# A change to a kernel

A Trainium2 kernel in Tile. Each change is traced through the code before it is run; then its result is given, and at the end why.

## The inputs

From the reference program:

~~~python
D_MODEL = 1024
BATCH = 1
SEQ = 256
DEPTH = 2
N_MIXERS = 2
N_EVEN = (DEPTH + 1) // 2
N_ODD = DEPTH // 2
ALPHA = (2.0 * DEPTH) ** 0.25
BETA_INIT = (8.0 * DEPTH) ** -0.25
LN_EPS = 1e-5
GDN_K_HEADS = 4
GDN_V_HEADS = 8
GDN_HEAD_K = 128
GDN_HEAD_V = 128
GDN_KDIM = GDN_K_HEADS * GDN_HEAD_K
GDN_VDIM = GDN_V_HEADS * GDN_HEAD_V
GDN_CONV = 4
GDN_CHUNK = 64
GDN_QKV = 2 * GDN_KDIM + GDN_VDIM
GDN_IN = GDN_QKV + GDN_VDIM + 2 * GDN_V_HEADS
GDN_EPS = 1e-6
SWA_Q_HEADS = 16
SWA_KV_HEADS = 2
SWA_GROUP = SWA_Q_HEADS // SWA_KV_HEADS
SWA_HEAD_DIM = 64
SWA_WINDOW = 128
SWA_BLOCK = 128
SWA_QDIM = SWA_Q_HEADS * SWA_HEAD_DIM
SWA_KVDIM = SWA_KV_HEADS * SWA_HEAD_DIM
SWA_IN = SWA_QDIM + 2 * SWA_KVDIM
REL_BUCKETS = 32
REL_MAX_DIST = 128
FFN_DIM = 2816
N_EXPERTS = 8
TOP_K = 2
EXPERT_DIM = 3584
N_HEADS = 8
HEAD_DIM = 128
ATTN_WIDTH = N_HEADS * HEAD_DIM
IDX_HEADS = 16
IDX_DIM = 64
TOPK_MAX = 256
Q_BLOCK = 128
D_RNN = 1408
RNN_BLOCKS = 16
CONV_WIDTH = 4
LRU_C = 8.0
def setup_inputs(seed=0):
    out = dict(first_inputs(seed))
    for name, value in second_inputs(seed + 1).items():
        if name != "x":
            out[name + "_2"] = value
    return out
def setup_inputs(seed=0):
    import zlib
    import numpy as np
    out = dict(_drawn_inputs(seed))
    spreads = {}
    factors = {'a_norm_w': 4.74,
     'b_b_in': 3.161,
     'b_sinks': 3.87,
     'norm_g_2': 3.681,
     'conv_b_2': 3.017,
     'b_rg_2': 8.0,
     'b_ig_2': 8.0,
     'final_g_2': 2.776}
    for name, (base, spread) in spreads.items():
        noise = np.random.default_rng([zlib.crc32(name.encode()), seed]).standard_normal(out[name].shape)
        drawn = base * np.exp(spread * noise) if base else spread * noise
        out[name] = __import__('jax').numpy.asarray(drawn.astype(out[name].dtype))
    for name, factor in factors.items():
        out[name] = (out[name] * factor).astype(out[name].dtype)
    return out
~~~

## The kernel

This version passes the check below. Parts that the changes do not touch are left out, as marked.

~~~python
import math
from contextlib import ExitStack
from itertools import chain, islice
import numpy as np
import concourse.bass as bass
import concourse.bacc as bacc
import concourse.tile as tile
from concourse import mybir
from concourse.masks import make_identity
from concourse.bass_utils import run_bass_kernel_spmd
F32 = mybir.dt.float32
F32R = mybir.dt.float32r
# ... lines 13 to 17 left out
P = 128
T = 256
D = 1024
KB = D // P
ALPHA = 4.0 ** 0.25
NEG = -1.0e30
RAWN = 2048
def dram(ap, offset, dims):
    return bass.AP(tensor=ap.tensor, offset=ap.offset + offset, ap=dims)
# ... lines 27 to 33 stand in the diff
    def __init__(self, ctx, tc, I):
        self.ctx, self.tc, self.nc, self.I = ctx, tc, tc.nc, I
        nc = self.nc
        pool = lambda name, **k: ctx.enter_context(tc.tile_pool(name=name, **k))
        self.const = pool("const", bufs=1)
        self.keep = pool("keep", bufs=1)
        self.small = pool("small", bufs=4)
        self.dpool = pool("dscr", bufs=1, space=bass.MemoryType.DRAM)
# ... lines 42 to 48 stand in the diff
        c = self.const
        self.ident = c.tile([P, P], F32, name="ident")
        make_identity(nc, self.ident)
        self.identR = c.tile([P, P], F32R, name="identR")
        nc.vector.tensor_copy(self.identR, self.ident)
        self.identH = c.tile([P, P], F16, name="identH")
        nc.vector.tensor_copy(self.identH, self.ident)
        self.mhalf = c.tile([P, 1], F32, name="mhalf")
# ... lines 57 to 59 left out
    def open_stream(self, raw, hil, spl=1024):
        cx = ExitStack()
        self.RAW, self.HIL, self.SPLN = raw, hil, spl
        self.stream = cx.enter_context(self.tc.tile_pool(name="stream", bufs=1, side="right", reuse_waits="tile"))
        return cx
# ... lines 65 to 68 left out
        return self.stream.tile([P, RAWN], F32, name="raw", bufs=self.RAW)
    def open_more(self, n):
        self.more, self.loads = n, -1
        self.morep = self.morecx.enter_context(self.tc.tile_pool(name="more", bufs=1, side="right", reuse_waits="tile"))
# ... lines 73 to 75 left out
    def load(self, src, nk, n):
        v = self.raw()[:, : nk * n].rearrange("p (k n) -> p k n", k=nk)
        self.nc.sync.dma_start(v, src.rearrange("(k p) n -> p k n", p=P))
        return v
    def split(self, raw, nk, n, p=P):
        nc = self.nc
        hi = self.stream.tile([P, self.SPLN], F32R, name="whi", bufs=self.HIL)
# ... lines 83 to 85 left out
        self.behind(nc.scalar.copy(hv, raw), self.fence_act)
        i = nc.vector.tensor_tensor(lv, raw, hv.bitcast(F32), op=ALU.subtract)
        self.behind(i, self.fence)
        return hv, lv
    def behind(self, i, other):
        if other is not None:
# ... lines 92 to 102 left out
    def lead(it, n):
        got = []
        for x in it:
            got.append(x)
            if len(got) > n:
                yield got.pop(0)
        yield from got
    def ahead(self, W, c0, n, m, kb=KB):
        key = (W.tensor.name, W.offset, c0)
        got, it = self.pre.setdefault(key, ([], None))
        if it is None:
            it = self.pieces(self.rows(W, c0, n), kb, n)
            self.pre[key] = (got, it)
        got += [next(it) for _ in range(m)]
    def wpieces(self, W, c0, n, kb):
        got, it = self.pre.pop((W.tensor.name, W.offset, c0), ((), None))
        return chain(got, it or self.pieces(self.rows(W, c0, n), kb, n))
    def pieces(self, src, kb, n):
        rk, sk = min(8, RAWN // n), min(8, self.SPLN // n)
        for k0 in range(0, kb, rk):
            nk = min(rk, kb - k0)
            raw = self.load(src(k0, nk), nk, n)
            for j in range(0, nk, sk):
                m = min(sk, nk - j)
                h, l = self.split(raw[:, j:j + m], m, n)
                yield k0 + j, m, h, l
    def rows(self, W, c0, n):
        return lambda k0, nk: W[k0 * P:(k0 + nk) * P, c0:c0 + n]
    def mm3(self, out, lh, ll, rh, rl, start, stop):
        mm = self.nc.tensor.matmul
        mm(out, lh, rh, start=start, stop=False, skip_group_check=True)
        mm(out, lh, rl, start=False, stop=False, skip_group_check=True)
        mm(out, ll, rh, start=False, stop=stop, skip_group_check=True)
    def psw(self):
        return self.pw.tile([P, 512], F32, name="w")
    def psa(self):
        return self.pa.tile([P, 512], F32, name="a")
    def later(self, gen):
        self.queue.append(gen)
# ... lines 142 to 151 left out
        while self.queue and (gen is None or gen in self.queue):
# ... lines 153 to 156 left out
    def all(*gens):
        for gen in gens:
            for _ in gen:
                pass
    @staticmethod
    def weave(a, b, first=0):
        yield from islice(b, first)
        for _ in a:
# ... lines 165 to 168 left out
    def side_step(self):
        self.owed += 1
        if self.side and self.owed >= self.SIDE:
            self.owed = 0
            if next(self.side, "end") == "end":
                self.side = None
    def finish_side(self):
        if self.side:
            for _ in self.side:
                pass
            self.side = None
    def proj_ct(self, *a, **k):
        for _ in self.ct(*a, **k):
            pass
    def proj_tok(self, *a, **k):
        for _ in self.tok(*a, **k):
            pass
    def ct(self, W, c0, ncols, x, evac, kb=KB):
        xh, xl = x
        nb = (ncols + P - 1) // P
        banks = [self.psw() for _ in range((nb + 1) // 2)]
        for k0, nk, h, l in self.wpieces(W, c0, ncols, kb):
            for b in range(nb):
                m = min(P, ncols - b * P)
                o = banks[b // 2][:m, (b % 2) * T:(b % 2) * T + T]
                for k in range(nk):
                    s = slice(b * P, b * P + m)
                    self.mm3(o, h[:, k, s], l[:, k, s], xh[:, k0 + k], xl[:, k0 + k],
                             start=(k0 + k == 0 and b % 2 == 0), stop=(k0 + k == kb - 1))
                yield
        for i, bank in enumerate(banks):
            n = min(2, nb - 2 * i)
            evac(2 * i, n, bank[:, : n * T].rearrange("p (b t) -> p b t", b=n))
    def tok(self, W, c0, ncols, x, evac, kb=KB):
        xh, xl = x
        banks = [self.psw(), self.psw()]
        for k0, nk, h, l in self.wpieces(W, c0, ncols, kb):
            for tb in range(2):
                s = slice(tb * P, tb * P + P)
                for k in range(nk):
                    self.mm3(banks[tb][:, :ncols], xh[:, k0 + k, s], xl[:, k0 + k, s], h[:, k], l[:, k],
                             start=(k0 + k == 0), stop=(k0 + k == kb - 1))
                    yield
        for tb in range(2):
            evac(tb, banks[tb][:, :ncols])
    def tok_first(self, W, c0, ncols, x, evac):
        xh, xl = x
        banks = [self.psw(), self.psw()]
        got = list(self.wpieces(W, c0, ncols, KB))
        for i in range(0, len(got), 2):
            for tb in range(2):
                s = slice(tb * P, tb * P + P)
                for k0, nk, h, l in got[i:i + 2]:
                    for k in range(nk):
                        self.mm3(banks[tb][:, :ncols], xh[:, k0 + k, s], xl[:, k0 + k, s], h[:, k], l[:, k],
                                 start=(k0 + k == 0), stop=(k0 + k == KB - 1))
        for tb in range(2):
            evac(tb, banks[tb][:, :ncols])
    def proj_out(self, W, kb, x, ps=None):
        xh, xl = x
        ps = ps or self.psa
        acc = [[ps() for _ in range(2)] for _ in range(2)]
        def run(piece, tb, cols=(0, 1)):
            k0, nk, h, l = piece
            s = slice(tb * P, tb * P + P)
            for k in range(nk):
                for c in cols:
                    cs = slice(c * 512, c * 512 + 512)
                    self.mm3(acc[tb][c], xh[:, k0 + k, s], xl[:, k0 + k, s], h[:, k, cs], l[:, k, cs],
                             start=(k0 + k == 0), stop=(k0 + k == kb - 1))
        tail = []
        for piece in self.pieces(self.rows(W, 0, D), kb, D):
            run(piece, 0)
            if piece[0] >= kb - (self.HIL - 1) * (self.SPLN // D):
                tail.append(piece)
# ... lines 244 to 251 left out
        return acc
    def to_xT(self, src, xT, tb):
        for half in range(2):
            i = self.to_xT_half(src[:, half * 512:half * 512 + 512], xT, tb, half)
        return i
    def to_xT_half(self, src, xT, tb, half):
        nc = self.nc
        xh, xl = xT
        s = slice(tb * P, tb * P + P)
        p = self.psa()
        for j in range(4):
            nc.tensor.transpose(p[:, j * P:(j + 1) * P], src[:, j * P:(j + 1) * P], self.ident)
        pv = p.rearrange("p (k t) -> p k t", k=4)
        hs = xh[:, half * 4:half * 4 + 4, s]
        self.last_act = nc.scalar.copy(hs, pv)
# ... lines 267 to 274 stand in the diff
        return t
    def ln_pool(self):
        self.lncx = ExitStack()
        self.lnp = self.lncx.enter_context(self.tc.tile_pool(name="lnp", bufs=1))
    def ln_params(self, i, j):
        self.gb = [self.bcast_row(self.I[n][i, j], D, n, self.lnp) for n in ("ln_g", "ln_b")]
    def layer_norm(self, acc, xt, want_T=True):
        nc = self.nc
# ... lines 283 to 288 stand in the diff
            r = xn[:, tb]
            st = self.small.tile([P, 2, 6], F32, name="lnst")
            for c, cs in enumerate(half):
                if not in_place:
                    nc.vector.scalar_tensor_tensor(r[:, cs], xt[:, tb, cs], ALPHA, acc[tb][c], op0=ALU.mult, op1=ALU.add)
                nc.vector.bn_stats(st[:, c], r[:, cs])
            ag = self.small.tile([P, 2], F32, name="lnag")
# ... lines 296 to 299 left out
            for c, cs in enumerate(half):
                nc.vector.scalar_tensor_tensor(r[:, cs], r[:, cs], ag[:, 0:1], G[:, cs], op0=ALU.subtract, op1=ALU.mult)
            for c, cs in enumerate(half):
                last = nc.vector.scalar_tensor_tensor(r[:, cs], r[:, cs], ve[:, 1:2], Bb[:, cs], op0=ALU.mult, op1=ALU.add)
        if want_T:
            for tb in range(2):
                for c, cs in enumerate(half):
                    self.fence = self.to_xT_half(xn[:, tb, cs], xT, tb, c)
                    self.behind(self.fence, last)
        if not in_place:
            self.lncx.close()
        return xn, xT
    def gdn(self, xT):
        nc, I, tc = self.nc, self.I, self.tc
        v = nc.vector
        W = I["a_w_in"][0]
        xh, xl = xT
        N = T + P
        mm = lambda o, a, b, st=True, sp=True: nc.tensor.matmul(o, a, b, start=st, stop=sp, skip_group_check=True)
        flat = lambda t: t.rearrange("p a b -> p (a b)")
        four = lambda t: t.rearrange("p (a b) -> p a b", a=4)
        with ExitStack() as cx:
            g = cx.enter_context(self.tc.tile_pool(name="gdn", bufs=1))
            sm = cx.enter_context(self.tc.tile_pool(name="gdns", bufs=2))
# ... lines 324 to 328 left out
            nc.scalar.dma_start(par[:64], dram(I["a_conv_w"], 0, [[P, 64], [1, P]]))
            pp = self.psa()
            nc.tensor.transpose(pp[:, :64], par[:64], self.ident[:64, :64])
            cw = g.tile([P, 4, 16], F32, name="cw")
            v.tensor_copy(flat(cw), pp[:, :64])
            al = self.bcast_row(I["a_a_log"], 8, "al", g)
            dtb = self.bcast_row(I["a_dt_bias"], 8, "dtb", g)
            nw = self.bcast_row(I["a_norm_w"], P, "nw", g)
# ... lines 337 to 354 left out
            cols = {"k0": 512, "v0": 1024, "v1": 1536, "z0": 2048, "z1": 2560, "q0": 0}
            pieces = self.lead(chain(*(self.pieces(self.rows(W, cols[o], 512), KB, 512) for o in ("k0",) + self.ORD)), self.LEAD)
# ... lines 357 to 361 left out
            def post_step():
                if post and next(post[0], "end") == "end":
                    post.pop(0)
            def ct(after):
                banks = [self.psw(), self.psw()]
                for k0, nk, h, l in islice(pieces, KB // 2):
                    for b in range(4):
                        for k in range(nk):
                            c = slice(b * P, b * P + P)
                            self.mm3(banks[b // 2][:, (b % 2) * T:(b % 2) * T + T], h[:, k, c], l[:, k, c],
                                     xh[:, k0 + k], xl[:, k0 + k], start=(k0 + k == 0 and b % 2 == 0), stop=(k0 + k == KB - 1))
                        yield
                drain()
                post.append(after(banks))
            def tok(after):
                banks = [self.psw(), self.psw()]
                for k0, nk, h, l in islice(pieces, KB // 2):
                    for tb in range(2):
                        s = slice(tb * P, tb * P + P)
                        for k in range(nk):
                            self.mm3(banks[tb], xh[:, k0 + k, s], xl[:, k0 + k, s], h[:, k], l[:, k],
                                     start=(k0 + k == 0), stop=(k0 + k == KB - 1))
# ... lines 384 to 441 left out
            G, nG, GA, GP = (g.tile([P, 2, 8], F32, name=n) for n in ("G", "nG", "GA", "GP"))
# ... lines 443 to 570 left out
            take = ct(lambda banks: banks)
# ... lines 572 to 590 left out
            gb = g.tile([P, 2, 16], F32, name="gb")
# ... lines 592 to 602 left out
            for lg in range(7):
# ... lines 604 to 608 left out
                sel = nc.gpsimd.affine_select
# ... lines 610 to 614 left out
            owed, rate = 0.0, self.S0
# ... lines 616 to 625 left out
            def newton(gi):
# ... lines 627 to 637 left out
                for it in range(2):
# ... lines 639 to 641 left out
                    E = sm.tile([P, 4, P], F16, name="E", tag="As", bufs=6)
# ... lines 643 to 699 left out
            def run(*gens):
                gens = list(gens)
                owed = 0.0
# ... lines 703 to 736 left out
    def prepare(self):
        nc, I, v = self.nc, self.I, self.nc.vector
# ... lines 739 to 741 left out
        with ExitStack() as cx:
# ... lines 743 to 763 left out
            self.before = c.tile([P, 8, 8], F32, name="before")
            nc.gpsimd.affine_select(self.before, one[:, :64].rearrange("p (a b) -> p a b", a=8), pattern=[[1, 8], [-1, 8]],
                                    compare_op=ALU.is_gt, fill=0.0, base=0, channel_multiplier=0)
            self.slots = c.tile([P, P], F32, name="slots")
            nc.gpsimd.iota(self.slots, pattern=[[1, P]], base=0, channel_multiplier=0, allow_small_or_imprecise_dtypes=True)
            self.b2_par = []
            for l in range(2):
# ... lines 771 to 775 left out
                pc = c.tile([P, 55], F32, name=f"pc{l}")
# ... lines 777 to 795 left out
        nc, I = self.nc, self.I
# ... lines 797 to 829 left out
    def swa(self, xT, scratch):
        nc, I = self.nc, self.I
        W = I["b_w_in"][0]
        N = 384
        with ExitStack() as cx:
            g = cx.enter_context(self.tc.tile_pool(name="swa", bufs=1))
            sm = cx.enter_context(self.tc.tile_pool(name="swas", bufs=3))
# ... lines 837 to 840 left out
            def evkv(b0, n, p):
# ... lines 842 to 847 left out
                pv = self.psa()
# ... lines 849 to 862 left out
            for nb in range(2):
                w = P if nb == 0 else T
                j0 = P if nb == 0 else 0
                for a in range(0, 16, 4):
# ... lines 867 to 873 left out
                    sc = sm.tile([P, 4, w], F32, name="sc")
# ... lines 875 to 892 left out
                    for jb in range(w // P):
                        pt = self.psa()
# ... lines 895 to 901 left out
                    pv = po[0:64].rearrange("p (a b t) -> p a b t", a=2, b=2)
                    for i in range(2):
                        hi = oT[0][64 * i:64 * i + 64, a // 2:a // 2 + 2, nb * P:nb * P + P]
                        lo = oT[1][64 * i:64 * i + 64, a // 2:a // 2 + 2, nb * P:nb * P + P]
                        nc.scalar.copy(hi, pv[:, :, i])
                        nc.vector.tensor_tensor(lo, pv[:, :, i], hi.bitcast(F32), op=ALU.subtract)
        self.ln_pool()
        self.ln_params(1, 0)
        return self.proj_out(I["b_w_out"][0], KB, oT)
    def route(self, xT):
# ... lines 912 to 914 left out
        mm = lambda o, a, b, st, sp: nc.tensor.matmul(o, a, b, start=st, stop=sp, skip_group_check=True)
        pl = self.psa()
        for k in range(KB):
            self.mm3(pl[:8, :T], self.rt[0][:, k], self.rt[1][:, k], xT[0][:, k], xT[1][:, k], start=(k == 0), stop=(k == KB - 1))
        lt = g.tile([8, T], F32, name="lt")
        v.tensor_copy(lt, pl[:8, :T])
        pt = self.psa()
        for tb in range(2):
            nc.tensor.transpose(pt[:, tb * 8:tb * 8 + 8], lt[:, tb * P:tb * P + P], self.ident[:8, :8])
        lg = g.tile([P, 2, 8], F32, name="lg")
        v.tensor_copy(lg.rearrange("p a b -> p (a b)"), pt[:, :16])
# ... lines 926 to 929 left out
        v.tensor_tensor(eq, a, b, op=ALU.is_equal)
# ... lines 931 to 937 left out
        sel = g.tile([P, 2, 8], F32, name="sel")
        v.tensor_scalar(sel, rank, 2.0, None, op0=ALU.is_lt)
# ... lines 940 to 944 left out
        pos = g.tile([P, 2, 8], F32, name="pos")
        v.tensor_copy(pos.rearrange("p a b -> p (a b)"), pp[:, 0:16])
        mxc = g.tile([P, 1], F32, name="mxc")
        v.tensor_reduce(mxc, pp[:, 16:24], axis=AX.X, op=ALU.max)
        return lg, rank, sel, pos, mxc
    def gates(self, lg, rank, sel, mxc):
# ... lines 951 to 953 left out
        most = g.tile([P, 1], I32, name="most")
        v.tensor_copy(most, mxc)
        first = g.tile([P, 2, 8], F32, name="first")
        v.tensor_scalar(first, rank, 1.0, None, op0=ALU.is_lt)
# ... lines 958 to 960 left out
        v.tensor_tensor(w, sel, first, op=ALU.subtract)
        v.tensor_tensor(w, w, lg, op=ALU.mult)
        v.tensor_reduce(top[:, :, 1], w, axis=AX.X, op=ALU.add)
        v.tensor_tensor(top[:, :, 1], top[:, :, 1], top[:, :, 0], op=ALU.subtract)
# ... lines 965 to 968 left out
        gates = g.tile([P, 2, 8], F32, name="gates")
        for tb in range(2):
            v.tensor_scalar(w[:, tb], sel[:, tb], top[:, tb, 1:2], None, op0=ALU.mult)
            v.tensor_tensor(top[:, tb, 0:1], top[:, tb, 0:1], top[:, tb, 1:2], op=ALU.subtract)
            v.scalar_tensor_tensor(gates[:, tb], first[:, tb], top[:, tb, 0:1], w[:, tb], op0=ALU.mult, op1=ALU.add)
        return gates, most
    def moe(self, xt, xT):
        nc, I = self.nc, self.I
        E, F = 8, 3584
        cx = ExitStack()
        if not self.more:
            self.open_more(self.MORE)
        self.moep = g = cx.enter_context(self.tc.tile_pool(name="moe", bufs=1))
        wg, wu, wd = I["moe_w_gate"][0], I["moe_w_up"][0], I["moe_w_down"][0]
        bank = [self.psw(), self.psw()]
        def dense():
            for k0, nk, h, l in self.wpieces(wg[0], 0, 512, KB):
                for tb in range(2):
                    for k in range(nk):
                        s = slice(tb * P, tb * P + P)
                        self.mm3(bank[tb], xT[0][:, k0 + k, s], xT[1][:, k0 + k, s], h[:, k], l[:, k],
                                 start=(k0 + k == 0), stop=(k0 + k == KB - 1))
                    yield
        first = dense()
        for _ in range(self.GA):
            next(first)
        lg, rank, sel, pos, mxc = self.route(xT)
        self.all(first)
# ... lines 997 to 1022 stand in the diff
                if beside and next(beside[0], "end") == "end":
                    beside.pop(0)
            def down(c, hh, hl):
                for k0, nk, h, l in wsrc(wd, (c * 512, c * 512 + 512), (0, D)):
                    for k in range(k0, k0 + nk):
                        for o in range(2):
                            cs = slice(o * 512, o * 512 + 512)
                            self.mm3(bank[o], hh[:, k], hl[:, k], h[:, k - k0, cs], l[:, k - k0, cs],
                                     start=(c == 0 and k == 0), stop=(c == nc_ - 1 and k == 3))
                        aside()
            prev = None
            for c in range(nc_):
                banks = []
                for W in (wg, wu):
# ... lines 1037 to 1048 stand in the diff
                    banks.append(b)
# ... lines 1050 to 1055 stand in the diff
                for j in range(4):
                    nc.tensor.transpose(p[:, j * P:j * P + P], s[:, j * P:j * P + P], self.ident)
                hh = g.tile([P, 4, P], F32R, name="hTh", tag="hTh", bufs=3)
                hl = g.tile([P, 4, P], F32R, name="hTl", tag="hTl", bufs=3)
                pv = p.rearrange("p (a b) -> p a b", a=4)
                nc.scalar.copy(hh, pv)
                nc.vector.tensor_tensor(hl, pv, hh.bitcast(F32), op=ALU.subtract)
                prev = (c, hh, hl)
            down(*prev)
# ... lines 1065 to 1071 stand in the diff
                for c in range(2):
                    yh, yl = (g.tile([P, 512], F32R, name=n, tag=n, bufs=3) for n in ("hTh", "hTl"))
                    nc.scalar.copy(yh, bank[c])
                    nc.vector.tensor_tensor(yl, bank[c], yh.bitcast(F32), op=ALU.subtract)
                    ys.append((yh, yl))
                    yield
                for tb in range(2):
                    for c in range(2):
                        cs = slice(c * 512, c * 512 + 512)
                        z = self.psa()
                        nc.tensor.matmul(z, pmT[:, tb], ys[c][0], start=True, stop=False)
                        nc.tensor.matmul(z, pmT[:, tb], ys[c][1], start=False, stop=True)
                        nc.vector.scalar_tensor_tensor(acc[:, tb, cs], z, gate(tb), acc[:, tb, cs], op0=ALU.mult, op1=ALU.add)
                        yield
            return add()
        def source(e):
            def src(W, r, c):
# ... lines 1089 to 1113 stand in the diff
        with self.tc.If(n > P):
            tab = g.tile([P, E, 2, 3], F32, name="tab")
            for tb in range(2):
                nc.vector.tensor_scalar(tab[:, :, tb, 0], pos[:, tb], -float(P), None, op0=ALU.add)
                nc.vector.tensor_copy(tab[:, :, tb, 1], sel[:, tb])
# ... lines 1119 to 1133 stand in the diff
        self.C128, self.S128, self.C64, self.S64 = (c.tile([P, T], F32, name=n) for n in ("C128", "S128", "C64", "S64"))
        with ExitStack() as cx:
            t = cx.enter_context(self.tc.tile_pool(name="rope", bufs=1))
            row = t.tile([1, 2, P], F32, name="row")
            inv = np.power(np.float32(10000.0), -np.arange(0, 128, 2, dtype=np.float32) / np.float32(128))
            for i in range(64):
                nc.gpsimd.memset(row[0:1, 0, i:i + 1], float(inv[i]))
            nc.vector.tensor_copy(row[0:1, 0, 64:128], row[0:1, 0, 0:64])
# ... lines 1142 to 1146 left out
            for i in range(2):
                nc.tensor.matmul(p[:, i:i + 1], row[0:1, i], one, start=(i == 0), stop=True, skip_group_check=True)
# ... lines 1149 to 1151 left out
            nc.scalar.dma_start(pi, dram(I["positions_2"], 0, [[0, P], [1, T]]))
# ... lines 1153 to 1159 left out
            for i, (C, S) in enumerate(((self.C128, self.S128), (self.C64, self.S64))):
# ... lines 1161 to 1165 left out
                v.tensor_scalar(k, k, magic, None, op0=ALU.subtract)
# ... lines 1167 to 1170 left out
                for j in range(P // h):
                    r = slice(j * h, j * h + h)
# ... lines 1173 to 1178 left out
    def idx_ahead(self, l):
# ... lines 1180 to 1182 left out
        self.ahead(self.I["w_in_2"][l], 2 * D, 512, 2)
    def rope(self, dst, p, n, C, S, h, sm, rows=P):
# ... lines 1185 to 1187 left out
        nc.vector.tensor_tensor(dst, p, b(C, slice(0, rows)), op=ALU.mult)
        for j in range(rows // h):
            o = slice(j * h, j * h + h)
            i = slice((j ^ 1) * h, (j ^ 1) * h + h)
            nc.vector.tensor_tensor(t[o, :n], p[i], b(S, o), op=ALU.mult)
        nc.gpsimd.tensor_tensor(dst, dst, t[:rows, :n], op=ALU.add)
    def rms(self, x, acc, G, pool, last=False):
        nc, v = self.nc, self.nc.vector
        xT = None if last else self.new_xT()
        for tb in range(2):
            o = pool.tile([P, D], F32, name="rmo", bufs=2)
            ss = self.small.tile([P, 4], F32, name="rms")
            for c in range(2):
                cs = slice(c * 512, c * 512 + 512)
                if acc is not None:
                    v.tensor_tensor(x[:, tb, cs], x[:, tb, cs], acc[tb][c], op=ALU.add)
                nc.scalar.activation(o[:, cs], x[:, tb, cs], AF.Square, accum_out=ss[:, c:c + 1])
            v.tensor_tensor(ss[:, 2:3], ss[:, 0:1], ss[:, 1:2], op=ALU.add)
            v.tensor_scalar(ss[:, 2:3], ss[:, 2:3], 1.0 / D, 1e-6, op0=ALU.mult, op1=ALU.add)
            nc.gpsimd.tensor_tensor(ss[:, 3:4], ss[:, 2:3], self.mhalf, op=ALU.pow)
            for c in range(2):
                cs = slice(c * 512, c * 512 + 512)
                v.scalar_tensor_tensor(o[:, cs], x[:, tb, cs], ss[:, 3:4], G[:, cs], op0=ALU.mult, op1=ALU.mult)
                if last:
                    nc.sync.dma_start(self.out[0, tb * P:tb * P + P, cs], o[:, cs])
# ... lines 1213 to 1222 stand in the diff
            o = o2[:, tb]
            s6 = self.small.tile([P, 2, 6], F32, name="lnst")
            for c, cs in enumerate(half):
                v.bn_stats(s6[:, c], x[:, tb, cs])
            a = self.small.tile([P, 2], F32, name="lnag")
            v.bn_aggr(a, s6)
            e = self.small.tile([P, 2], F32, name="lnve")
            v.tensor_scalar(e[:, 0:1], a[:, 1:2], 1e-5, None, op0=ALU.add)
            nc.gpsimd.tensor_tensor(e[:, 1:2], e[:, 0:1], self.mhalf, op=ALU.pow)
            q = self.small.tile([P, 4], F32, name="rms")
            for cs in half:
                v.scalar_tensor_tensor(x[:, tb, cs], x[:, tb, cs], a[:, 0:1], G[:, cs], op0=ALU.subtract, op1=ALU.mult)
            for c, cs in enumerate(half):
                v.scalar_tensor_tensor(x[:, tb, cs], x[:, tb, cs], e[:, 1:2], B[:, cs], op0=ALU.mult, op1=ALU.add)
                nc.scalar.activation(o[:, cs], x[:, tb, cs], AF.Square, accum_out=q[:, c:c + 1])
            v.tensor_tensor(q[:, 2:3], q[:, 0:1], q[:, 1:2], op=ALU.add)
            v.tensor_scalar(q[:, 2:3], q[:, 2:3], 1.0 / D, 1e-6, op0=ALU.mult, op1=ALU.add)
            nc.gpsimd.tensor_tensor(q[:, 3:4], q[:, 2:3], self.mhalf, op=ALU.pow)
            for c, cs in enumerate(half):
                v.scalar_tensor_tensor(o[:, cs], x[:, tb, cs], q[:, 3:4], G2[:, cs], op0=ALU.mult, op1=ALU.mult)
                self.fence = self.to_xT_half(o[:, cs], xT, tb, c)
        return xT
# ... lines 1245 to 1249 left out
    def layer2(self, l, x, xT, g_next):
        nc, I, v = self.nc, self.I, self.nc.vector
        W = I["w_in_2"][l]
        NB = 11
        mm = lambda o, a, b, st=True, sp=True: nc.tensor.matmul(o, a, b, start=st, stop=sp, skip_group_check=True)
        cx = ExitStack()
        g = cx.enter_context(self.tc.tile_pool(name=f"b2{l}", bufs=1))
        sm = cx.enter_context(self.tc.tile_pool(name=f"b2s{l}", bufs=2))
        self.b2_consts(g)
        xh, xl = xT
        vv = self.new_x()
        def evv(half):
            return lambda tb, p: nc.scalar.copy(vv[:, tb, half * 512:half * 512 + 512], p)
        self.tok_first(W, 2 * D, 512, xT, evv(0))
        h, lo = self.idx_w
        bk = self.psw()
        for k in range(KB):
            self.mm3(bk[:80, :T], h[:, k], lo[:, k], xh[:, k], xl[:, k], start=(k == 0), stop=(k == KB - 1))
        iwT = sm.tile([P, T], F32, name="iwT", tag="t2", bufs=3)
        nc.scalar.mul(iwT[64:80], bk[64:80, :T], 1.0 / 32)
        ik = g.tile([P, 1, T], F32, name="ik")
        self.rope(ik[0:64], bk[0:64, :T].rearrange("p (b t) -> p b t", b=1), 1, self.C64, self.S64, 32, sm, 64)
        nc.scalar.copy(ik[64:128], ik[0:64])
        iw = g.tile([P, 2, 16], F32, name="iw")
        bw = self.psa()
        for tb in range(2):
            nc.tensor.transpose(bw[:, tb * 16:tb * 16 + 16], iwT[64:80, tb * P:tb * P + P], self.ident[64:80, 64:80])
# ... lines 1277 to 1282 left out
        pc, pb, sp2, sp4 = self.b2_par[l]
        xc = g.tile([P, NB, T], F32, name="xc", tag="X11")
        scr = [self.dpool.tile([NB * P, T], F32, name=f"scr{l}{i}") for i in range(3)]
        by128 = lambda t: t.rearrange("(b p) t -> p b t", p=P)
        by88 = lambda t: t.rearrange("(n p) t -> p n t", p=88)
        def evxr(b0, n, p, base=0):
            for j in range(n):
                b = base + b0 + j
                t = xc[:, b]
                nc.scalar.activation(t, p[:, j], AF.Identity, scale=pc[:, 33 + b:34 + b], bias=pc[:, 44 + b:45 + b])
                for s in range(1, 4):
                    q = (3 - s) * 11 + b
                    v.scalar_tensor_tensor(t[:, s:], p[:, j, :T - s], pc[:, q:q + 1], t[:, s:], op0=ALU.mult, op1=ALU.add)
            bs = slice(base + b0, base + b0 + n)
            nc.sync.dma_start(by128(scr[0])[:, bs], xc[:, bs])
        def gates(half, th, tl):
            ns = slice(8 * half, 8 * half + 8)
# ... lines 1300 to 1302 left out
            for n in ("w_rg_2", "w_ig_2"):
                raw = self.raw()[:88, :8 * 88].rearrange("p (k n) -> p k n", k=8)
                nc.sync.dma_start(raw, I[n][l, ns].rearrange("n i o -> i n o"))
                ws.append(self.split(raw, 8, 88, 88))
            yield
            for j in range(0, 8, 4):
                js = slice(j, j + 4)
                nc.scalar.copy(xh88[:88, js], xl88[:88, js])
                lo88 = xl88[:88, js].bitcast(F32R)
                nc.gpsimd.tensor_tensor(lo88, xl88[:88, js], xh88[:88, js].bitcast(F32), op=ALU.subtract)
            for i, (wh, wl) in enumerate(ws):
                for j in range(0, 8, 2):
                    bank = self.psw()
                    for b in range(2):
                        self.mm3(bank[:88, b * T:b * T + T], wh[:, j + b], wl[:, j + b], xh88[:88, j + b],
# ... lines 1318 to 1367 left out
        def project_qkv():
            for name, tag, c0 in (("qT", "Q11", 0), ("kT", "K11", D)):
                dst = qkv[name] = g.tile([P, 8, T], F32, name=name, tag=tag)
# ... lines 1371 to 1378 left out
        for tb in range(2):
            w = P if tb == 0 else T
            sc = g.tile([P, w], F32, name=f"sc{tb}")
# ... lines 1382 to 1440 left out
        for tb in range(2):
            w = P if tb == 0 else T
            nj = w // P
            q0 = slice(tb * P, tb * P + P)
            for a in range(0, 8, 4):
                po = self.psa()
                for a2 in (a, a + 2):
# ... lines 1448 to 1451 left out
                    sc = sm.tile([P, 2, w], F32, name="at", tag="sc", bufs=3)
                    v.scalar_tensor_tensor(sc, ps[:, :2 * w].rearrange("p (a k) -> p a k", a=2), 128.0 ** -0.5,
                                           selb[tb][:, None, :].to_broadcast([P, 2, w]), op0=ALU.mult, op1=ALU.add)
                    mx = sm.tile([P, 2], F32, name="amx")
                    v.tensor_reduce(mx, sc, axis=AX.X, op=ALU.max)
                    v.tensor_scalar(mx, mx, -1.0, None, op0=ALU.mult)
                    su = sm.tile([P, 2], F32, name="asu")
                    for i in range(2):
                        nc.scalar.activation(sc[:, i], sc[:, i], AF.Exp, bias=mx[:, i:i + 1], accum_out=su[:, i:i + 1])
                    v.reciprocal(su, su)
                    for i in range(2):
                        v.tensor_scalar(sc[:, i], sc[:, i], su[:, i:i + 1], None, op0=ALU.mult)
                    self.step(4)
                    pt = self.psa()
                    for i in range(2):
                        for jb in range(nj):
                            nc.tensor.transpose(pt[:, (i * nj + jb) * P:(i * nj + jb + 1) * P], sc[:, i, jb * P:jb * P + P], self.ident)
                    pT = sm.tile([P, 2, nj, P], F32, name="apT")
                    nc.scalar.copy(pT.rearrange("p a b c -> p (a b c)"), pt[:, :2 * w])
# ... lines 1471 to 1481 left out
        for a in range(0, 8, 2):
            nc.scalar.copy(yah[:, a:a + 2], ga[:, a:a + 2])
            nc.gpsimd.tensor_tensor(yal[:, a:a + 2], ga[:, a:a + 2], yah[:, a:a + 2].bitcast(F32), op=ALU.subtract)
        self.finish()
        mgT = self.new_xT()
        for half in range(2):
            def evya(b0, n, p, half=half):
                bs = slice(half * 4 + b0, half * 4 + b0 + n)
# ... lines 1490 to 1493 left out
                v.scalar_tensor_tensor(mgT[1][:, bs], y, 0.5, mgT[0][:, bs].bitcast(F32), op0=ALU.mult, op1=ALU.subtract)
            self.proj_ct(I["w_out_attn_2"][l], 512 * half, 512, (yah, yal), evya)
        cx.close()
        with ExitStack() as cx:
            lp = cx.enter_context(self.tc.tile_pool(name=f"rms{l}", bufs=1))
            G = self.bcast_row(g_next, D, "rg", lp)
            acc = self.proj_out(I["w_o_2"][l], KB, mgT)
            if l == 0:
                self.idx_ahead(1)
            return self.rms(x, acc, G, lp, last=(l == 1))
    def ffn(self, xT):
        nc, I = self.nc, self.I
# ... lines 1506 to 1508 left out
        cx = ExitStack()
        self.ln_pool()
        f = cx.enter_context(self.tc.tile_pool(name="ffn", bufs=1))
# ... lines 1512 to 1514 left out
        while c0 < Fd:
# ... lines 1516 to 1523 left out
            def evu(b0, nb, p, c0=c0):
# ... lines 1525 to 1527 left out
                nc.scalar.copy(hh[:, b:b + nb], s[:, :nb])
                nc.vector.tensor_tensor(hl[:, b:b + nb], s[:, :nb], hh[:, b:b + nb].bitcast(F32), op=ALU.subtract)
            self.proj_ct(wg, c0, n, xT, evg)
            self.proj_ct(wu, c0, n, xT, evu)
            c0 += n
        self.ln_params(0, 1)
        acc = self.proj_out(wd, nf, (hh, hl))
        cx.close()
        return acc, relrow
def body(ctx, tc, I, out, upto=99, only2=False, start=1):
# ... lines 1538 to 1543 stand in the diff
        nc.sync.dma_start(out.rearrange("b (t p) d -> p (b t) d", p=P), x)
    if only2:
        net.tables = ctx.enter_context(tc.tile_pool(name="tables", bufs=1, side="right"))
        net.prepare()
        st = net.open_stream(3, 6)
        net.idx_ahead(0)
    else:
        st = net.open_stream(3, 6)
        xT = net.new_xT()
        for tb in range(2):
            net.fence = net.to_xT(xt[:, tb], xT, tb)
        net.fence_act = net.last_act
        if start == 1:
            acc = net.gdn(xT)
        st.close()
        net.tables = ctx.enter_context(tc.tile_pool(name="tables", bufs=1, side="right"))
        st = net.open_stream(7, 3, 2048)
        if start == 1:
            net.ahead(I["ffn_w_gate"][0], 0, 512, 1)
            xt, xT = net.layer_norm(acc, xt)
        if upto > 1 and start <= 2:
            acc, relrow = net.ffn(xT)
            net.ahead(I["b_w_in"][0], 1024, 256, 1)
            xt, xT = net.layer_norm(acc, xt)
        if start > 2:
            relrow = net.prepare()
        if upto > 2 and start <= 3:
            acc = net.swa(xT, relrow)
            net.open_more(net.MORE)
            net.ahead(I["moe_w_gate"][0, 0], 0, 512, 1)
# ... lines 1574 to 1589 stand in the diff
            st = net.open_stream(3, 6)
        if upto < 5:
            done(xt)
            return st.close()
    net.out = out
    if only2:
      with tc.tile_pool(name="rms_in", bufs=1) as lp:
        xT = net.rms(xt, None, net.bcast_row(I["norm_g_2"][0], D, "rg", lp), lp)
    net.layer2(1, xt, net.layer2(0, xt, xT, I["norm_g_2"][1]), I["final_g_2"])
    st.close()
_INS = ["x", "a_w_in", "a_conv_w", "a_a_log", "a_dt_bias", "a_norm_w", "a_w_out", "b_w_in", "b_b_in", "b_sinks",
        "b_w_out", "rel_bias", "ffn_w_gate", "ffn_w_up", "ffn_w_down", "moe_router", "moe_w_gate", "moe_w_up",
        "moe_w_down", "ln_g", "ln_b", "positions_2", "norm_g_2", "w_in_2", "conv_w_2", "conv_b_2", "w_rg_2", "b_rg_2",
        "w_ig_2", "b_ig_2", "lru_lambda_2", "w_out_attn_2", "w_out_rnn_2", "w_o_2", "final_g_2"]
def kernel(**inputs):
    nc = bacc.Bacc("TRN2", target_bir_lowering=False, num_devices=1)
    arrays, I = {}, {}
    for name in _INS:
        a = np.ascontiguousarray(inputs[name])
        arrays[f"in_{name}"] = a
        I[name] = nc.dram_tensor(f"in_{name}", a.shape, mybir.dt.from_np(a.dtype), kind="ExternalInput").ap()
    out = nc.dram_tensor("out_x", (1, T, D), F32, kind="ExternalOutput").ap()
# ... lines 1612 to 1615 left out
~~~

## The check

Each version is built for the chip and then run in the instruction-level simulator with its race detector on. The run must end, and the outputs must be finite and agree with the reference within bounds. A version can fail by a data race, a semaphore race, a deadlock, NaN or inf, wrong values, a read of memory that it has not written, or a refusal by the build. The simulator fills memory that was never written with NaN and refuses most reads of bytes that still belong to an earlier tile. Tile gives a tile its slot at its first write; tiles of one tag take their slots in the order in which the code first writes them, while other ready work may be reordered; a deadlock over slots is found when the kernel is built. The race detector takes semaphore waits and drains, with what follows from them, as order. Queue order serves between TensorE's matmuls and transposes, except in the row-tile case below; on another engine it does not order a compute instruction's write after an earlier compute instruction's read, whatever the distance. It also counts as data races, when nothing orders them, two engines on one PSUM bank and 32-partition quadrant, reads included; two matmuls from different row tiles of one tiling mode into one bank and quadrant; and two Pool instructions in which different Q7 cores both read or both write the same 16 partitions, the cores being counted from each operand's start partition. A wait on an engine's compute instruction covers its earlier compute instructions. Most reads of SBUF or PSUM bytes last written under another tensor's name are refused, padding included.

## Change 1, to the kernel above

~~~diff
--- before.py
+++ after.py
@@ -27,7 +27,7 @@
 class Net:
     FB = 4
     SIDE = 12
-    MORE = 5
+    MORE = 4
     GA = 2
     ORDERED = (mybir.EngineType.PE,)
     S0, S1, S2, DV, DEP, LEAD, SL, SL2, ORD = 1.5, 0.75, 0.75, 0, 2, 2, 7, 2, ('v0', 'v1', 'q0', 'z0', 'z1')
@@ -42,7 +42,7 @@
         self.pw = pool("pw", bufs=4, space=bass.MemoryType.PSUM)
         self.pa = pool("pa", bufs=4, space=bass.MemoryType.PSUM)
         self.queue = []
-        self.side, self.owed = None, 0
+        self.side, self.owed, self.live = None, 0, 0
         self.pre = {}
         self.more, self.loads, self.morecx = 0, 0, ExitStack()
         self.fence = self.fence_act = None
@@ -267,8 +267,8 @@
         return nc.vector.tensor_tensor(xl[:, half * 4:half * 4 + 4, s], pv, hs.bitcast(F32), op=ALU.subtract)
     def new_xT(self):
         return (self.keep.tile([P, KB, T], F32R, name="xTh"), self.keep.tile([P, KB, T], F32R, name="xTl"))
-    def new_x(self):
-        return self.keep.tile([P, 2, D], F32, name="xt", bufs=2)
+    def new_x(self, dt=F32):
+        return self.keep.tile([P, 2, D], dt, name=f"xt{1 - self.live}")
     def bcast_row(self, src_ap, n, name, pool=None, bufs=None):
         t = (pool or self.keep).tile([P, n], F32, name=name, **({"bufs": bufs} if bufs else {}))
         self.nc.sync.dma_start(t, dram(src_ap, 0, [[0, P], [1, n]]))
@@ -283,6 +283,7 @@
         G, Bb = self.gb
         in_place = acc is None
         xn = xt if in_place else self.new_x()
+        self.live ^= not in_place
         xT = self.new_xT() if want_T else None
         half = [slice(c * 512, c * 512 + 512) for c in range(2)]
         for tb in range(2):
@@ -997,26 +998,43 @@
         gd = [g.tile([P, 512], F32, name="gd", tag=n, bufs=3) for n in ("hTh", "hTl")]
         for tb in range(2):
             (nc.scalar.copy if tb else nc.vector.tensor_copy)(gd[tb], bank[tb])
-        gT = [self.keep.tile([P, 2, KB, P], F32R, name=n, tag=t) for n, t in (("gh", "xTh"), ("gl", "xTl"))]
-        def gather(e, col, out):
-            pm = g.tile([P, 2, P], F32, name="pm", bufs=3)
-            for tb in range(2):
-                pc, sc = col(tb)
-                i = nc.vector.tensor_scalar(pm[:, tb], self.slots, pc, sc, op0=ALU.is_equal, op1=ALU.mult)
-            gh, gl = (t[:, e % 2] for t in gT)
-            out[:] = pm, gh, gl
-            yield i
+        gh = self.keep.tile([P, KB, 2, P], F32R, name="gh", tag="xTh")
+        gl = g.tile([P, KB, 2, P], F32R, name="gl")
+        xtok = []
+        def select(cols):
+            pm = g.tile([P, 2, 2, P], F32R, name="pm", bufs=2)
+            for e, col in enumerate(cols):
+                for tb in range(2):
+                    pc, sc = col(tb)
+                    i = nc.vector.tensor_scalar(pm[:, tb, e], self.slots, pc, sc, op0=ALU.is_equal, op1=ALU.mult)
+            return pm, i
+        def gather_one(pm, e, x):
             for k0 in range(0, KB, 4):
                 p = self.psa()
                 for k in range(4):
                     for tb in range(2):
-                        nc.tensor.matmul(p[:, k * P:k * P + P], xt[:, tb, (k0 + k) * P:(k0 + k + 1) * P], pm[:, tb],
+                        nc.tensor.matmul(p[:, k * P:k * P + P], x[:, tb, (k0 + k) * P:(k0 + k + 1) * P], pm[:, tb, e].bitcast(F32),
                                          start=(k == 0 and tb == 0), stop=(tb == 1), skip_group_check=True)
-                pv = p.rearrange("p (k s) -> p k s", k=4)
-                nc.scalar.copy(gh[:, k0:k0 + 4], pv)
-                nc.vector.tensor_tensor(gl[:, k0:k0 + 4], pv, gh[:, k0:k0 + 4].bitcast(F32), op=ALU.subtract)
+                pv, ks = p.rearrange("p (k s) -> p k s", k=4), slice(k0, k0 + 4)
+                nc.scalar.copy(gh[:, ks, e], pv)
+                nc.vector.tensor_tensor(gl[:, ks, e], pv, gh[:, ks, e].bitcast(F32), op=ALU.subtract)
                 yield
-        def expert(wsrc, pm, gh, gl, gate, beside, first=None):
+        def gather_two(pm):
+            for k0 in range(0, KB, 2):
+                for src, dst in zip(xtok, (gh, gl)):
+                    p = self.psa()
+                    for k in range(2):
+                        for tb in range(2):
+                            nc.tensor.matmul(p[:, k * T:k * T + T], src[:, tb, (k0 + k) * P:(k0 + k + 1) * P],
+                                             pm[:, tb].rearrange("p a b -> p (a b)"),
+                                             start=(k == 0 and tb == 0), stop=(tb == 1), skip_group_check=True)
+                    dv, pv = dst[:, k0:k0 + 2].rearrange("p k e s -> p k (e s)"), p.rearrange("p (k s) -> p k s", k=2)
+                    if dst is gh:
+                        nc.scalar.copy(dv, pv)
+                    else:
+                        nc.vector.tensor_copy(dv, pv)
+                    yield
+        def expert(wsrc, pm, e, gate, beside, then, first=None):
             bank = [self.psa(), self.psa()]
             nc_ = F // 512
             def aside():
@@ -1037,12 +1055,12 @@
                     b = self.psw()
                     if c == 0 and W is wg and first:
                         for tb in range(2):
-                            nc.tensor.matmul(b, pm[:, tb], first[tb], start=(tb == 0), stop=(tb == 1), skip_group_check=True)
+                            nc.tensor.matmul(b, pm[:, tb, e].bitcast(F32), first[tb], start=(tb == 0), stop=(tb == 1), skip_group_check=True)
                         banks.append(b)
                         continue
                     for k0, nk, h, l in wsrc(W, (0, D), (c * 512, 512)):
                         for k in range(nk):
-                            self.mm3(b, gh[:, k0 + k], gl[:, k0 + k], h[:, k], l[:, k],
+                            self.mm3(b, gh[:, k0 + k, e], gl[:, k0 + k, e], h[:, k], l[:, k],
                                      start=(k0 + k == 0), stop=(k0 + k == KB - 1))
                         aside()
                         aside()
@@ -1050,6 +1068,8 @@
                 s = g.tile([P, 512], F32, name="s")
                 nc.scalar.activation(s, banks[0], AF.Silu)
                 nc.vector.tensor_tensor(s, s, banks[1], op=ALU.mult)
+                if c == nc_ - 1:
+                    then()
                 if prev:
                     down(*prev)
                 p = self.psa()
@@ -1065,7 +1085,7 @@
             def add():
                 pt = self.psa()
                 for tb in range(2):
-                    nc.tensor.transpose(pt[:, tb * P:tb * P + P], pm[:, tb], self.ident)
+                    nc.tensor.transpose(pt[:, tb * P:tb * P + P], pm[:, tb, e].bitcast(F32), self.ident)
                 pmT = g.tile([P, 2, P], F32R, name="pmT", bufs=2)
                 nc.scalar.copy(pmT.rearrange("p a b -> p (a b)"), pt[:, :T])
                 ys = []
@@ -1089,25 +1109,46 @@
                 W, kb = W[e, r[0]:r[1]], (r[1] - r[0]) // P
                 return self.wpieces(W, c[0], c[1], kb)
             return src
-        got = [[] for _ in range(E)]
-        take = [gather(e, lambda tb, e=e: (pos[:, tb, e:e + 1], sel[:, tb, e:e + 1]), got[e]) for e in range(E)]
-        self.fence = next(take[0])
-        self.all(take[0])
+        cols = [lambda tb, e=e: (pos[:, tb, e:e + 1], sel[:, tb, e:e + 1]) for e in range(E)]
+        pm, self.fence = select(cols[:2])
+        self.all(gather_one(pm, 0, xt))
+        xscr = self.dpool.tile([T, D], F32, name="xscr")
+        nc.scalar.dma_start(xscr.rearrange("(t p) d -> p t d", p=P), xt)
         gates, most = self.gates(lg, rank, sel, mxc)
-        acc = self.new_x()
-        for tb in range(2):
-            nc.scalar.mul(acc[:, tb], xt[:, tb], ALPHA)
-        beside = []
+        def tokens():
+            xtok[:] = [self.new_x(F32R), self.keep.tile([P, 2, D], F32R, name="xtokl", tag="xTl")]
+            for tb in range(2):
+                nc.scalar.copy(xtok[0][:, tb], xt[:, tb])
+                yield
+                nc.vector.tensor_tensor(xtok[1][:, tb], xt[:, tb], xtok[0][:, tb].bitcast(F32), op=ALU.subtract)
+                yield
+                nc.scalar.mul(xt[:, tb], xt[:, tb], ALPHA)
+                yield
+        def load_gb():
+            gb.append(self.new_x())
+            for i in range(2):
+                nc.sync.dma_start(gb[0][:, i], dram(I["ln_b" if i else "ln_g"][1, 1], 0, [[0, P], [1, D]]))
+            yield
+        acc, gb = xt, []
+        beside = [gather_one(pm, 1, xt), tokens()]
+        nxt = []
         for e in range(E):
-            beside += take[e + 1:e + 2]
-            add = expert(source(e), *got[e], lambda tb, e=e: gates[:, tb, e:e + 1], beside, gd if e == 0 else None)
+            def then():
+                if e % 2 == 1 and e < E - 1:
+                    nxt[:] = [select(cols[e + 1:e + 3])[0]]
+                    beside.append(gather_two(nxt[0]))
+                    if e == E - 3:
+                        beside.append(load_gb())
+            add = expert(source(e), pm, e % 2, lambda tb, e=e: gates[:, tb, e:e + 1], beside, then, gd if e == 0 else None)
             self.all(*beside)
             beside[:] = [add]
+            if e % 2 == 1 and nxt:
+                pm = nxt.pop()
         self.all(add)
         self.fence = None
-        self.overflow(gather, expert, pos, sel, gates, most)
-        return acc, cx
-    def overflow(self, gather, expert, pos, sel, gates, most):
+        self.overflow(xscr, select, gather_one, expert, pos, sel, gates, most)
+        return acc, gb[0], cx
+    def overflow(self, xscr, select, gather, expert, pos, sel, gates, most):
         nc, I, g = self.nc, self.I, self.moep
         E = 8
         n = nc.values_load(most[0:1, 0:1], min_val=0, max_val=T)
@@ -1119,15 +1160,17 @@
                 nc.vector.tensor_copy(tab[:, :, tb, 2], gates[:, tb])
             scr = self.dpool.tile([E, P, 6], F32, name="moetab")
             nc.sync.dma_start(scr.rearrange("e p c -> p e c"), tab.rearrange("p e a b -> p e (a b)"))
+            x = self.keep.tile([P, 2, D], F32, name="xo", tag="xTl")
+            nc.sync.dma_start(x, xscr.rearrange("(t p) d -> p t d", p=P))
             with self.tc.For_i(0, E, 1) as i:
                 cur = g.tile([P, 2, 3], F32, name="cols")
                 nc.sync.dma_start(cur.rearrange("p a b -> p (a b)"), scr[bass.ds(i, 1)].rearrange("o p c -> p (o c)"))
-                got = []
-                self.all(gather(0, lambda tb: (cur[:, tb, 0:1], cur[:, tb, 1:2]), got))
+                pm, _ = select([lambda tb: (cur[:, tb, 0:1], cur[:, tb, 1:2])])
+                self.all(gather(pm, 0, x))
                 def dyn(W, r, c):
                     return self.pieces(lambda k0, nk: W[bass.ds(i, 1), r[0] + k0 * P:r[0] + (k0 + nk) * P, c[0]:c[0] + c[1]]
                                        .rearrange("o k n -> (o k) n"), (r[1] - r[0]) // P, c[1])
-                self.all(expert(dyn, *got, lambda tb: cur[:, tb, 2:3], []))
+                self.all(expert(dyn, pm, 0, lambda tb: cur[:, tb, 2:3], [], lambda: None))
     def rope_tables(self):
         nc, I = self.nc, self.I
         c = self.tables
@@ -1213,10 +1256,10 @@
                 else:
                     self.to_xT_half(o[:, cs], xT, tb, c)
         return xT
-    def norm_in(self, x, GB, pool):
+    def norm_in(self, x, gb, G2, pool):
         nc, v = self.nc, self.nc.vector
         xT = self.new_xT()
-        G, B, G2 = GB
+        G, B = gb[:, 0], gb[:, 1]
         half = [slice(c * 512, c * 512 + 512) for c in range(2)]
         o2 = pool.tile([P, 2, D], F32, name="o2")
         for tb in range(2):
@@ -1538,6 +1581,7 @@
     nc = tc.nc
     net = Net(ctx, tc, I)
     xt = net.new_x()
+    net.live = 1
     for tb in range(2):
         nc.sync.dma_start(xt[:, tb], I["x"][0, tb * P:tb * P + P])
     def done(x):
@@ -1574,16 +1618,15 @@
             xt, xT = net.layer_norm(acc, xt)
             net.ahead(I["moe_w_gate"][0, 0], 0, 512, 1)
         if upto > 3:
-            acc, cx = net.moe(xt, xT)
+            acc, gb, cx = net.moe(xt, xT)
             net.close_more()
             lp = cx.enter_context(tc.tile_pool(name="lnp", bufs=1))
             st.close()
             st = net.open_stream(3, 6)
             if upto > 4:
                 net.idx_ahead(0)
-            GB = [net.bcast_row(I[n][1, 1], D, n, lp) for n in ("ln_g", "ln_b")]
-            GB.append(net.bcast_row(I["norm_g_2"][0], D, "rg", lp))
-            xt, xT = acc, net.norm_in(acc, GB, lp)
+            G2 = net.bcast_row(I["norm_g_2"][0], D, "rg", lp)
+            xt, xT = acc, net.norm_in(acc, gb, G2, lp)
             cx.close()
         else:
             st.close()
~~~

### Trace

1. Hunks in order.
   - `MORE` 5→4: one fewer 8 KiB `raw` slot in pool "more".
   - `live` is added, and `new_x` gives a single-slot tile `xt0` or `xt1` with an optional dtype.
   - `layer_norm` flips `live`.
   - `moe`: `gh` on tag xTh, `gl` in pool "moe", `pm` [P,2,2,P] F32R with 2 slots; new `select`, `gather_one`, `gather_two`; `expert` takes `e` and `then`.
   - `add` transposes `pm[:, tb, e]`.
   - The main loop works in pairs, with `xscr` in DRAM, `tokens` and `load_gb`; `acc` is `xt`.
   - `overflow` reloads `x` from `xscr` on tag xTl.
   - `norm_in` takes `gb` and `G2`; `body` sets `net.live = 1`.

2. Does `new_x` ever hand out the slot of a live tile? The first call with live 0 gives `xt1`, then live=1. The GDN norm writes `xt0` (live 0), the FFN norm `xt1` (live 1), the SWA norm `xt0` (live 0). In each, `xn` and `xt` differ. In `moe`, `xt` is `xt0`, so `new_x(F32R)` is `xt1`, whose previous holder was last read in the SWA norm. `load_gb` takes `xt1` again, and `layer2`'s `vv` takes `xt1` after `norm_in` has read `gb`. `x` stays in `xt0` through both `layer2` calls. `self.live ^= not in_place` on 0 or 1 stays an integer. Every reuse follows its last reader in traced order, so no slot cycle arises.

3. Do `gh` and `xtokl` collide with xT? `gh` on xTh is 8·2·128·4 = 8192 B, equal to [P,8,256]. Its first write is in `gather_one(pm, 0, xt)`, after `self.all(first)` and `route`, the last readers of xT. `xtokl` on xTl is 2·1024·4 = 8192 B and is first written in `tokens`. Tag order is xT lo, `xtokl`, `xo`, then `norm_in`'s lo. Closed.

4. Space during `moe`: "more" loses 8 KiB; "moe" gains `gl` at 8 KiB, and `pm` goes from 3·1 KiB to 2·2 KiB. Net growth is 1 KiB. `keep` is unchanged. The later "lnp" pool loses two 4 KiB rows. The total depends on left-out tiles and cannot be formed.

5. `gather_one`, e=0: for k0=0 four 128-column groups fill one bank, with `start` only on k=0, tb=0. The Trainium skill's PSUM page says that this clears the whole bank's bits, so the other groups' first matmuls overwrite and tb=1 adds. `pm[:, tb, 0]` and `pm[:, tb, 1]` are both written by `select(cols[:2])`. The operands are F32 against F32 after the bitcast. ScalarE copies hi, then VectorE reads the same bank only once hi exists, so the two readers are ordered.

6. `gather_two`: for k0=0, k=0 and 1 fill columns 0–255 and 256–511. The moving operand `pm[:, tb]` is 256 wide, e then slot. The destination `dst[:, 0:2]` viewed "p k (e s)" has the same order. Both operands are F32R, written as F32R by `select` and `tokens`. Values: `pm` is 0 or 1, so hi and lo pass unchanged; the earlier code selected and then split, giving the same pair.

7. Are tokens ready, and is `xt` scaled too early? `beside = [gather_one(pm, 1, xt), tokens()]`: every gather read of `xt` is traced before the first `nc.scalar.mul(xt...)`. For tb=0, the ACT copy writes `xtok[0]`, the VectorE subtract reads it and `xt`, and the mul comes after that VectorE read, which itself follows the ACT copy. That chain orders the in-place write after both readers. The `xscr` DMA's read of `xt` is traced earlier, a tracked write-after-read. `self.all(*beside)` finishes tokens before `add` of expert 0, the first accumulation into `acc`, enters `beside`.

8. Trips of the loop.
   - e=0: `then()` does nothing, since e is even. During it `gather_one` fills `gh[:, ks, 1]` while PE reads `gh[..., 0]`, which are disjoint bytes.
   - e=1: `beside` is [add0]. At c=6 the gate and up matmuls of the last chunk are traced; then `then()` selects cols 2 and 3 into the second `pm` slot and appends `gather_two`. Its writes to `gh` and `gl` follow all PE reads of expert 1.
   - After the loop body `pm = nxt.pop()`. `add` of expert 1 keeps its own old `pm` argument.
   - e=3: the third `pm` needs the first slot. Its last reader is `add` of expert 1, run beside expert 2.
   - e=5: `gather_two` for 6 and 7, then `load_gb`, whose DMA overwrites `xt1` after the last read of `xtok[0]`.
   - e=7: no select, `nxt` is empty, and the final `self.all(add)` runs.
   The late-bound `e` in `then` is read inside that same trip.

9. PSUM slots, pool "pa" with 4. Beside expert 2, `add` of expert 1 holds two banks plus `pt`. Can expert 2's banks block it? In c=0 there are 2 weights × 2 pieces × 2 asides = 8 steps. `add` has 2+4 yields, so it has ended before expert 2's first `down` at c=1. At the end of e=1, `down` holds two banks and `gather_two` uses the others one at a time, each freed by its evacuation, which waits on its own matmuls and on earlier PE reads. No cycle.

10. Could the gb DMA, waiting on the SP queue, block weights needed by `gather_two`? Those matmuls need only earlier work, and its loads are traced before the DMA. A delay only.

11. `overflow`: `x` comes from `xscr`, written before scaling, so the unscaled rows are used. `select` with one column writes `pm[:, tb, 0]`, and only e=0 is read by `gather`, `expert` and `add`. `xo` is written in full before the loop. `gh`, `gl` and `acc` exist already.

12. `norm_in`: `gb[0]` is [P,2,D], with rows 0 and 1 loaded from ln_g and ln_b at [1,1], under the name that reads them. The slices `gb[:, 0]` and `gb[:, 1]` give the old G and B. `G2` is still a row in `lp`.

13. Nothing found produces a failure. The riskiest new access is the in-place `nc.scalar.mul(xt[:, tb], xt[:, tb], ALPHA)` under several readers; the `beside` order and the VectorE subtract before it close it. Remaining doubt lies in the 1 KiB growth against an unseen total and in the left-out `raw` rotation with `MORE = 4`. The forecast is a pass.

Verdict before the run: it passes the check (chance of passing: 82 in 100).

### Result

The version passed the check.

## Why change 1 passed

A near version deadlocked:

~~~text
DeadlockException: Deadlock detected!
Tile xt0_13499 (needed by I-13560, InstTensorCopy from kernel.py::1306) is waiting for a slot of tag 'xt0' (without tag= or offset=, a tile's tag is its name) of pool 'keep' (bufs=1); all of that tag's slots are held by xt0_4973.
Tile w_15479 (needed by I-15487, InstMatmult from kernel.py::133) is waiting for a slot of tag 'w' (without tag= or offset=, a tile's tag is its name) of pool 'pw' (bufs=4); all of that tag's slots are held by w_13500, w_13501, w_15400, w_15401.
[cut]
~~~

From that version to this one:

~~~diff
--- before.py
+++ after.py
@@ -43,5 +43,5 @@
         self.pa = pool("pa", bufs=4, space=bass.MemoryType.PSUM)
         self.queue = []
-        self.side, self.owed, self.flip = None, 0, 0
+        self.side, self.owed, self.live = None, 0, 0
         self.pre = {}
         self.more, self.loads, self.morecx = 0, 0, ExitStack()
@@ -268,7 +268,6 @@
     def new_xT(self):
         return (self.keep.tile([P, KB, T], F32R, name="xTh"), self.keep.tile([P, KB, T], F32R, name="xTl"))
-    def new_x(self):
-        self.flip = 1 - self.flip
-        return self.keep.tile([P, 2, D], F32, name=f"xt{self.flip}")
+    def new_x(self, dt=F32):
+        return self.keep.tile([P, 2, D], dt, name=f"xt{1 - self.live}")
     def bcast_row(self, src_ap, n, name, pool=None, bufs=None):
         t = (pool or self.keep).tile([P, n], F32, name=name, **({"bufs": bufs} if bufs else {}))
@@ -285,4 +284,5 @@
         in_place = acc is None
         xn = xt if in_place else self.new_x()
+        self.live ^= not in_place
         xT = self.new_xT() if want_T else None
         half = [slice(c * 512, c * 512 + 512) for c in range(2)]
@@ -1117,5 +1117,5 @@
         gates, most = self.gates(lg, rank, sel, mxc)
         def tokens():
-            xtok[:] = [self.new_x().bitcast(F32R), self.keep.tile([P, 2, D], F32R, name="xtokl", tag="xTl")]
+            xtok[:] = [self.new_x(F32R), self.keep.tile([P, 2, D], F32R, name="xtokl", tag="xTl")]
             for tb in range(2):
                 nc.scalar.copy(xtok[0][:, tb], xt[:, tb])
@@ -1126,5 +1126,4 @@
                 yield
         def load_gb():
-            self.flip = 1 - self.flip
             gb.append(self.new_x())
             for i in range(2):
@@ -1583,4 +1582,5 @@
     net = Net(ctx, tc, I)
     xt = net.new_x()
+    net.live = 1
     for tb in range(2):
         nc.sync.dma_start(xt[:, tb], I["x"][0, tb * P:tb * P + P])
~~~

The easiest place to break is `vv = self.new_x()` in `layer2`, because `x` stays live there: `rms` later adds `acc` to it.

`new_x` now names `xt{1 - self.live}`, and only `body` (`net.live = 1`) and `self.live ^= not in_place` change `live`. The first tile is `xt1`; the GDN, FFN and SWA norms take `xt0`, `xt1`, `xt0`, leaving live 0. The hi token copy (`xtok[0]`), `gb` and both `vv` tiles therefore take `xt1`, each after its last holder's readers. `acc` is `xt`, in `xt0`.

The near version flipped at every call. After SWA flip is 0; `tokens` makes it 1; `load_gb` flips back, then `new_x` flips to 1 again, so `gb` is `xt1`. Nothing flips back before `vv`, which asks for `xt0`. The message agrees: `xt0_13499`, needed by an InstTensorCopy (likely the copy in `evv`), waits on `xt0_4973` (likely live `x`). That holder's later reads in `rms` depend on `vv`, and `w_13500` and `w_13501`, likely the `tok_first` banks, stay held.

The slot rule comes from the message: with bufs=1 a tile waits until the holder is released. The near version gave no program. This version passed in the simulator; on a chip it is not run.

The old kernel had one tag, `bufs=2`, with no name to pick.

The trace in hindsight. The forecast was right. Step 2 decided it: it ran `live` through the three norms, `tokens`, `load_gb` and both `vv` calls, and the near version fails at the first of those two `vv` calls. Step 10 is false in "its loads are traced before the DMA": `gather_two` loads nothing; its matmuls read only `xtok` and `pm`, both on chip. Its closing holds, since those matmuls are traced before the `gb` DMA and need no later weight. The other counts recompute: 1 KiB net growth, 8 aside calls against 6 yields, last chunk c=6. Steps 4 and 13 left the space total and the `raw` rotation open on left-out lines; the passing build and run settle both.

To carry over. When a two-buffer tag becomes two single-slot names picked by state, list every allocating call, later layers included, and check that each picks the name the live tile does not hold.
